# A change to a kernel

A Trainium2 kernel in Tile for eight cores. Each change is traced through the code before it is run; then its result is given, and at the end why.

## The inputs

From the reference program:

~~~python
D_MODEL = 1024
BATCH = 1
SEQ = 1024
DEPTH = 2
CHUNK = 64
Q_BLOCK = 128
N_MEM = 256
EPS = 1e-6
DA_HEADS = 4
DA_DIM = 64
DA_VDIM = 2 * DA_DIM
SB_HEADS = 4
SB_DIM = 64
MLA_HEADS = 4
MLA_NOPE = 64
MLA_ROPE = 32
MLA_V = 64
MLA_Q_RANK = 256
MLA_KV_RANK = 128
ROPE_THETA = 10000.0
NUM_BUCKETS = 32
MAX_DISTANCE = 128
MEM_HEADS = 4
MEM_DIM = 64
D_FF = 4 * D_MODEL
MIX_WIDTH = DA_HEADS * DA_VDIM + SB_HEADS * SB_DIM + MLA_HEADS * MLA_V
IN_SIZES = (DA_HEADS * 2 * DA_DIM, DA_HEADS * 2 * DA_DIM, DA_HEADS * DA_VDIM,
            SB_HEADS * SB_DIM, SB_HEADS * SB_DIM, SB_HEADS * SB_DIM,
            MLA_Q_RANK, MLA_KV_RANK, MLA_ROPE)
IN_COLS = sum(IN_SIZES)
kernel_name = "hybrid_chunk_causal_diff_sb_mla_trunk"
~~~

The reference program's inputs, by name, type and shape, before any split over the cores:

~~~text
x: bfloat16 [1, 1024, 1024]
mem: bfloat16 [1, 256, 1024]
rel_bias: bfloat16 [32, 8]
mix_norm_g: bfloat16 [2, 1024]
w_in: bfloat16 [2, 1024, 2720]
da_q_norm_g: bfloat16 [2, 64]
da_k_norm_g: bfloat16 [2, 64]
da_lambda: bfloat16 [2, 4, 64]
da_subln_g: bfloat16 [2, 128]
sb_out_g: bfloat16 [2, 64]
mla_cq_norm_g: bfloat16 [2, 256]
mla_ckv_norm_g: bfloat16 [2, 128]
w_mla_uq: bfloat16 [2, 256, 384]
w_mla_ukv: bfloat16 [2, 128, 512]
mla_q_norm_g: bfloat16 [2, 96]
mla_k_norm_g: bfloat16 [2, 96]
mla_out_g: bfloat16 [2, 64]
w_out: bfloat16 [2, 1024, 1024]
memx_norm_g: bfloat16 [2, 1024]
mem_norm_g: bfloat16 [2, 1024]
w_mem_q: bfloat16 [2, 1024, 256]
w_mem_kv: bfloat16 [2, 1024, 512]
mem_q_norm_g: bfloat16 [2, 64]
mem_k_norm_g: bfloat16 [2, 64]
w_mem_o: bfloat16 [2, 256, 1024]
ffn_norm_g: bfloat16 [2, 1024]
w_ff1: bfloat16 [2, 1024, 4096]
w_ff2: bfloat16 [2, 4096, 1024]
~~~

## The kernel

This version passes the check below. Parts that the changes do not touch are left out, as marked.

~~~python
import math
from contextlib import ExitStack
import ml_dtypes
import numpy as np
import concourse.bass as bass
from concourse import mybir
F = mybir.dt.float32
B = mybir.dt.bfloat16
H = mybir.dt.float16
FR = mybir.dt.float32r
ACT = mybir.ActivationFunctionType
ALU = mybir.AluOpType
AX = mybir.AxisListType.X
ALL = [list(range(8))]
ROWS = ("core_a", "core_b", "hbm")
EPS = 1e-6
NEG = -1.0e9
L = 2
NW = 6
# ... lines 20 to 60 left out
def kernel(tc, ins, outs):
    nc = tc.nc
    V, S, G, T = nc.vector, nc.scalar, nc.gpsimd, nc.tensor
# ... lines 64 to 68 left out
    with ExitStack() as es:
        C = es.enter_context(tc.tile_pool(name="const", bufs=1))
        WP = es.enter_context(tc.tile_pool(name="wts", bufs=NW))
        W2 = es.enter_context(tc.tile_pool(name="wsm", bufs=1))
        A = es.enter_context(tc.tile_pool(name="act", bufs=1))
        R2 = es.enter_context(tc.tile_pool(name="rot", bufs=2))
        PS = es.enter_context(tc.psum_pool(name="ps", bufs=4))
        PB = es.enter_context(tc.psum_pool(name="pb", bufs=2))
        D = es.enter_context(tc.tile_pool(name="dram", bufs=1, space=bass.MemoryType.DRAM))
        def ps(shape=None, dt=F):
            return PS.tile(shape or [128, 512], dt, name="ps")
        def big():
            return PB.tile([128, 1024], F, name="big")
        S.preload_act_table_set("natural_log_exp_and_others")
        x = C.tile([128, 1024], F, name="x")
        xb = A.tile([128, 1024], B, name="xb", tag="xo")
        nc.sync.dma_start(out=xb[:], in_=ins["x"][0])
        comb = A.tile([128, 11 * 128], B, name="comb", tag="y")
        nc.sync.dma_start(out=comb[:], in_=com_t[:])
        gslot = {}
        def gain_rows(gt, o, at, name, src, n, rep=1):
            if rep == 1:
                G.dma_start(out=gt[at:at + n, :], in_=src)
            else:
                for i in range(rep):
                    G.dma_start(out=gt[at:at + n, 64 * i:64 * i + 64], in_=src)
# ... lines 95 to 101 stand in the diff
        at = gain_rows(growA, 0, at, "cq", ins["mla_cq_norm_g"][:, :].rearrange("l (k p) -> (l k) p", p=128), 4)
        at = gain_rows(growA, 0, at, "ckv", ins["mla_ckv_norm_g"][:, :], 2)
        win0 = ins["w_in"][0].rearrange("(k p) n -> p k n", p=128)
        def load_in_part(win, wi, ids):
            for i in ids:
                wi[i] = wload(win[:, :, i * 512:min(2720, i * 512 + 512)], (8, min(512, 2720 - i * 512)))
        def load_lat(l):
            wuq = W2.tile([128, 2, 384], B, name="wuq")
            nc.sync.dma_start(out=wuq[:], in_=ins["w_mla_uq"][l].rearrange("(k p) n -> p k n", p=128))
# ... lines 111 to 122 stand in the diff
        pid = nc.sync.partition_id()
        half = nc.sync.snap(pid & 1)
        rope = C.tile([128, 33], F, name="rope")
# ... lines 126 to 140 stand in the diff
            o = ro[0]
            ro[0] += w
            S.dma_start(out=rows[:, o:o + w], in_=ins[key][:, :].rearrange("l n -> (l n)").partition_broadcast(128))
            return rowf[:, o:o + w].rearrange("p (l n) -> p l n", l=layers)
        gdq = rows_bc("da_q_norm_g", 64)
# ... lines 146 to 169 stand in the diff
            pg = ps()
            T.transpose(pg[:, 0:n], gf[:], identf[0:n, 0:n])
            V.tensor_copy(out=gcol[:, o:o + n], in_=pg[:, 0:n])
        gain_cols(growA, 32, 0, "om")
        def gc(name, l, n, per=None):
            o = gslot[name] + l * (per or n)
# ... lines 176 to 181 stand in the diff
            S.activation(t[:, 0:w], ss, ACT.Ln, scale=1.0 / n, bias=epsc[:, 0:1])
# ... lines 183 to 192 stand in the diff
            sv = sq[:, 0:gn * dn].rearrange("p (g d) -> p g d", g=gn)
            S.activation(sv, src3, ACT.Square)
            ss = R2.tile([128, 16], F, name="gss")
            V.reduce_sum(out=ss[:, 0:gn], in_=sv, axis=AX)
            r = R2.tile([128, 16], F, name="grs")
            rsq(r[:, 0:gn], ss[:, 0:gn], dn)
            return r
        def bc(r, gn, dn):
            return r[:, 0:gn].unsqueeze(2).to_broadcast([128, gn, dn])
        def transT(src, n, gain, hl=None, base=0, tag="h"):
            hi, lo = hl or (A.tile([128, 8, 128], B, name="hi_" + tag), A.tile([128, 8, 128], B, name="lo_" + tag))
            for c in range(0, n, 4):
                m = min(4, n - c)
                p = ps()
                for i in range(m):
                    T.transpose(p[:, i * 128:i * 128 + 128], src[:, (c + i) * 128:(c + i + 1) * 128], ident)
                pv = p[:, 0:m * 128].rearrange("p (a b) -> p a b", a=m)
                gv = gain[:, c:c + m].unsqueeze(2).to_broadcast([128, m, 128])
                o = slice(base + c, base + c + m)
                V.tensor_tensor(out=hi[:, o], in0=pv, in1=gv, op=ALU.mult)
                hf = R2.tile([128, 4, 128], F, name="hf", tag="gsq")
                for i in range(m):
                    S.activation(hf[:, i], p[:, i * 128:i * 128 + 128], ACT.Copy, scale=gain[:, c + i:c + i + 1])
                V.tensor_tensor(out=lo[:, o], in0=hf[:, 0:m], in1=hi[:, o], op=ALU.subtract)
            return hi, lo
        def mm2(p, hl, nk, w, first=True, last=True, base=0):
            for k0 in range(0, nk, 4):
                for i in range(2):
                    for k in range(k0, min(k0 + 4, nk)):
                        T.matmul(p, hl[i][:, base + k], w(k), start=(first and k == 0 and i == 0), stop=(last and i == 1 and k == nk - 1))
        def split16(src, hi, lo):
            S.copy(out=hi, in_=src)
            V.tensor_tensor(out=lo, in0=src, in1=hi, op=ALU.subtract)
        def alltoall(dst, src, pat="R p S f -> S p R f"):
# ... lines 227 to 233 stand in the diff
                cc.remote_dma_broadcast_einops(dst, src, remote_sem=recv, repeat=pat)
# ... lines 235 to 240 stand in the diff
        V.memset(k2[64:68], 1.0)
        V.memset(q2[64:128], 0.0)
        memK = C.tile([128, 4, 256], F, name="memK")
        memV = C.tile([128, 4, 2, 128], H, name="memV")
        def load_in(l):
            wi = [None] * 6
            win = ins["w_in"][l].rearrange("(k p) n -> p k n", p=128)
            load_in_part(win, wi, (5, 4))
            wl = load_lat(l)
            load_in_part(win, wi, (0, 1, 3, 2))
            return (wi,) + wl
        li = [0.8 - 0.6 * math.exp(-0.3 * l) for l in range(L)]
# ... lines 253 to 255 left out
        def setup_bias():
            relw = relb[:].to_broadcast([32, 128])
            drs = []
            for v in range(2):
                p = ps()
# ... lines 261 to 285 left out
        def memory_kv():
            nkvf = C.tile([128, 1], F, name="nkvf")
            V.tensor_scalar(out=nkvf[:], in0=kvf, scalar1=-1.0, scalar2=1.0, op0=ALU.mult, op1=ALU.add)
            moutk = A.tile([128, 256], F, name="moutk")
            moutv = A.tile([128, 256], H, name="moutv")
            mf2 = A.tile([128, 2, 1024], F, name="mf", tag="t9")
            for t in range(2):
                mf = mf2[:, t]
                G.tensor_copy(out=mf, in_=memb[:, t])
                r = row_rstd(memb[:, t], 1024)
                hl = transT(mf, 8, gc("memn", 0, 8), hl=(A.tile([128, 8, 128], B, name="hi_m", tag="acc"), A.tile([128, 8, 128], B, name="lo_m", tag="qq")))
                p = ps()
                mm2(p[:, 0:128], hl, 8, lambda k: wmk[:, k])
                kv = R2.tile([128, 2, 64], F, name="mkv")
                S.activation(kv[:].rearrange("p a b -> p (a b)"), p[:, 0:128], ACT.Copy, scale=r[:])
                rg = grp_rstd(kv[:], 2, 64)
                kn = R2.tile([128, 2, 64], F, name="mkn")
                V.tensor_tensor(out=kn[:], in0=kv[:], in1=bc(rg, 2, 64), op=ALU.mult)
                V.tensor_tensor(out=kn[:], in0=kn[:], in1=gek[:].to_broadcast([128, 2, 64]), op=ALU.mult)
                V.tensor_scalar(out=kn[:], in0=kn[:], scalar1=kvf, scalar2=None, op0=ALU.mult)
                V.scalar_tensor_tensor(out=kn[:], in0=kv[:], scalar=nkvf[:], in1=kn[:], op0=ALU.mult, op1=ALU.add)
                knw = kn[:].rearrange("p a b -> p (a b)")
                V.tensor_copy(out=moutv[:, t * 128:t * 128 + 128], in_=knw)
# ... lines 309 to 323 stand in the diff
                V.tensor_copy(out=t[:, 4:6], in_=gc("sbo", l, 1).to_broadcast([128, 2]))
                V.tensor_copy(out=t[:, 6:8], in_=gc("mlo", l, 1).to_broadcast([128, 2]))
                gy.append(t)
            V.tensor_scalar(out=gffn[:], in0=gcol[:, gslot["ffn"]:gslot["ffn"] + 16], scalar1=0.125, scalar2=None, op0=ALU.mult)
        comr = C.tile([128, 3 * 128], FR, name="comr")
        G.tensor_copy(out=comr[:], in_=comb[:, 0:384])
        eye4 = C.tile([4, 4, 128], H, name="eye4")
        G.tensor_copy(out=eye4[:].rearrange("p a b -> p (a b)"), in_=comb[0:4, 896:1408])
        identr, trir, onesr = comr[:, 0:128], comr[:, 128:256], comr[:, 256:384]
        tabr = C.tile([128, 768], FR, name="tabr")
        G.tensor_copy(out=tabr[:], in_=tabf0[:, 0:768])
        sel = C.tile([128, 2], F, name="sel")
        V.tensor_copy(out=sel[:], in_=tabf0[:, 768:770])
# ... lines 337 to 346 stand in the diff
            r1 = row_rstd(x[:], 1024)
            r1q = R2.tile([128, 1], F, name="r1q")
            V.tensor_scalar(out=r1q[:], in0=r1[:], scalar1=0.125, scalar2=None, op0=ALU.mult)
            hl = transT(x[:], 8, gc("mix", l, 8))
            stA = A.tile([128, 8, 256], H, name="stA", tag="t4a")
            stS = A.tile([128, 8, 256], H, name="stS", tag="t4b")
            stB = A.tile([96, 8, 256], F, name="stB", tag="t8a")
            stC = A.tile([128, 8, 516], H, name="stC", tag="t8b")
            rB = A.tile([100, 8, 256], F, name="rB", tag="rB")
            rC = A.tile([128, 8, 516], H, name="rC", tag="rC")
            G.memset(rB[96:100, :, 128:256], 1.0)
            if l == 0:
                drs = setup_bias()
            G.memset(stC[:, :, 128:130], 1.0)
            G.memset(stC[:, :, 450:452], 1.0)
            def proj(i):
                n = min(512, 2720 - i * 512)
                p = ps()
                mm2(p[:, 0:n], hl, 8, lambda k: wi[i][:, k])
                return p
            def units16(tg, dst):
                st = R2.tile([128, 8, 128], H, name="hl16")
                split16(tg, st[:, :, 0:64], st[:, :, 64:128])
                pp = PS.tile([128, 8, 128], H, name="ps")
# ... lines 371 to 373 left out
            def unit_dst(st):
                def go(pp, qk):
                    S.copy(out=st[:, 0:4, qk * 128:qk * 128 + 128], in_=pp[:, 0:4])
                    V.tensor_copy(out=st[:, 4:8, qk * 128:qk * 128 + 128], in_=pp[:, 4:8])
                return go
            def normed(p, qk):
                t = R2.tile([128, 8, 64], F, name="pr")
                S.activation(t[:].rearrange("p a b -> p (a b)"), p[:], ACT.Copy, scale=r1[:])
                rg = grp_rstd(t[:], 8, 64)
                tn = R2.tile([128, 8, 64], F, name="prn")
                V.tensor_tensor(out=tn[:], in0=t[:], in1=bc(rg, 8, 64), op=ALU.mult)
                gg = (gdq if qk == 0 else gdk)[:, l].unsqueeze(1).to_broadcast([128, 8, 64])
                V.tensor_tensor(out=tn[:], in0=tn[:], in1=gg, op=ALU.mult)
                return tn
            def values(src, scale, o, w, lo_o):
                vf = R2.tile([128, 4, 128], F, name="vf", tag="sp")[:, :, 0:w]
                if scale is None:
                    S.copy(out=vf, in_=src)
                else:
                    S.activation(vf, src, ACT.Copy, scale=scale)
                ch = stC[:, :, o:o + w].rearrange("p (h m) t -> p h m t", m=2)
                cl = stC[:, :, lo_o:lo_o + w].rearrange("p (h m) t -> p h m t", m=2)
                V.tensor_copy(out=ch[:, :, 0], in_=vf)
# ... lines 397 to 402 stand in the diff
            S.activation(lat[:, 256:416], p5[:, 0:160], ACT.Copy, scale=r1[:])
            S.activation(lat[:, 0:256], p4[:, 256:512], ACT.Copy, scale=r1[:])
            p0 = proj(0)
            latn = A.tile([128, 384], F, name="latn")
            rq = row_rstd(lat[:, 0:256], 256)
            V.tensor_scalar(out=latn[:, 0:256], in0=lat[:, 0:256], scalar1=rq[:], scalar2=None, op0=ALU.mult)
            rk = row_rstd(lat[:, 256:384], 128)
            V.tensor_scalar(out=latn[:, 256:384], in0=lat[:, 256:384], scalar1=rk[:], scalar2=None, op0=ALU.mult)
            gl3 = A.tile([128, 3], F, name="gl3")
            V.tensor_copy(out=gl3[:, 0:2], in_=gc("cq", l, 2))
            V.tensor_copy(out=gl3[:, 2:3], in_=gc("ckv", l, 1))
            values(p4[:, 0:256].rearrange("p (h t) -> p h t", h=4), r1[:], 258, 64, 322)
# ... lines 415 to 417 left out
            pk = ps()
            mm2(pk[:], lh, 1, lambda k: wukv[:, k], base=2)
            pq = ps()
            mm2(pq[:, 0:384], lh, 2, lambda k: wuq[:, k])
            units16(t0[:], lambda pp: unit_dst(stA)(pp, 0))
# ... lines 423 to 439 left out
            t = R2.tile([128, 8, 64], F, name="pr")
# ... lines 441 to 444 left out
            def dst(pp):
                sv = stS[:].rearrange("p (h c) f -> p h c f", c=2)
# ... lines 447 to 453 left out
            for qk in range(2):
                t = mt[qk]
                rg = grp_rstd(t[:], 4, 96)
                tn = R2.tile([128, 4, 96], F, name="mqn", tag="prn")
                V.tensor_tensor(out=tn[:], in0=t[:], in1=bc(rg, 4, 96), op=ALU.mult)
                gg = gmq if qk == 0 else gmk
                V.tensor_tensor(out=tn[:], in0=tn[:], in1=gg[:, l].unsqueeze(1).to_broadcast([128, 4, 96]), op=ALU.mult)
                cosb = rope[:, 0:16].unsqueeze(1).to_broadcast([128, 4, 16])
                sinb = rope[:, 16:32].unsqueeze(1).to_broadcast([128, 4, 16])
                rt = R2.tile([128, 4, 4, 16], F, name="rt", tag="sp")
                x1, x2 = tn[:, :, 64:80], tn[:, :, 80:96]
# ... lines 465 to 469 left out
                V.tensor_tensor(out=x2, in0=rt[:, 2], in1=rt[:, 3], op=ALU.add)
                p2 = ps()
                for h in range(4):
                    T.transpose(p2[0:96, h * 128:h * 128 + 128], tn[:, h], ident)
                sv = stB[:, :, qk * 128:qk * 128 + 128].rearrange("p (h m) t -> p h m t", m=2)
# ... lines 475 to 483 stand in the diff
            wmq = wmem[:, 0:2048].rearrange("p (a b) -> p a b", a=8)
            wmo = wmem[:, 2048:4096].rearrange("p (a b) -> p a b", a=2)
            nc.sync.dma_start(out=wmq, in_=ins["w_mem_q"][l].rearrange("(k p) n -> p k n", p=128))
            nc.sync.dma_start(out=wmo, in_=ins["w_mem_o"][l].rearrange("(k p) n -> p k n", p=128))
            w1v = ins["w_ff1"][l].rearrange("(k p) n -> p k n", p=128)
            w2v = ins["w_ff2"][l].rearrange("(c k p) n -> c p k n", p=128, k=8)
            def load1(c, pool=None, tag=None):
                return wload(w1v[:, :, c * 512:c * 512 + 512], (8, 512), pool, tag)
            def load2(hh, c, pool=None, tag=None):
                return wload(w2v[c][:, :, hh * 512:hh * 512 + 512], (8, 512), pool, tag)
            w1s = [load1(c) for c in range(3)]
# ... lines 495 to 501 stand in the diff
                n = b + 1
                p = big() if n > 4 else ps()
                for c in range(0, n, 4):
                    m = min(4, n - c)
                    has = max(0, (c + m) - max(c, n - 2))
                    T.matmul(p[:, c * 128:(c + m) * 128], qq[:, b], rDA[:, c:c + m, 128:256], start=True, stop=(has == 0))
# ... lines 508 to 511 left out
                V.reduce_max(out=mxA[:, b:b + 1], in_=p[:, 0:n * 128], axis=AX)
                if b % 4 == 3:
                    pt = ps()
                    T.transpose(pt[0:4, 0:128], mxA[:, b - 3:b + 1], ident)
                    V.tensor_tensor(out=q2[64:68, b - 3:b + 1], in0=pt[0:4, 0:128].unsqueeze(1).to_broadcast([4, 4, 128]), in1=eye4[:], op=ALU.mult)
            qs = A.tile([128, 4, 128], H, name="qs")
            ql = A.tile([64, 4, 128], H, name="ql")
            qt = R2.tile([128, 2, 4, 128], H, name="qt", tag="sp")
            V.tensor_scalar(out=qt[:, 0], in0=rSB[:, 0:8:2, 0:128], scalar1=sel[:, 0:1], scalar2=None, op0=ALU.mult)
            V.scalar_tensor_tensor(out=qt[:, 1], in0=rSB[:, 1:8:2, 0:128], scalar=sel[:, 1:2], in1=qt[:, 0], op0=ALU.mult, op1=ALU.add)
# ... lines 522 to 524 left out
            acc = A.tile([128, 512], FR, name="acc")
            AT = [None] * 4
            ATA = A.tile([128, 20 * 128], H, name="ATA", tag="t8a")
            def sb_pair(p):
# ... lines 529 to 531 left out
                rl_ = ql[:, p:4].rearrange("p a b -> p (a b)")
# ... lines 533 to 537 left out
                zm = R2.tile([128, 2, 512], FR, name="zm", bufs=1)[:, :, 0:n]
                V.tensor_scalar(out=zm, in0=zp, scalar1=0.0, scalar2=None, op0=ALU.max)
                na = R2.tile([128, 2, 512], F, name="na")[:, :, 0:n]
                V.scalar_tensor_tensor(out=na, in0=zm.bitcast(F), scalar=-2.0, in1=zp, op0=ALU.mult, op1=ALU.add)
                S.activation(na, na, ACT.Exp)
                lg = R2.tile([128, 2, 512], FR, name="lg", bufs=1)[:, :, 0:n]
                S.activation(lg, na, ACT.Ln, bias=1.0)
                for src in (zm, lg):
                    for e in range(2):
                        T.matmul(zp[:, e], trir, src[:, e], start=False, stop=False, skip_group_check=True)
                    T.matmul(zp[:, 0], onesr, src[:, 1], start=False, stop=False, skip_group_check=True)
                if p < 3:
                    for e in range(2):
# ... lines 551 to 563 stand in the diff
                AT[p] = a
            ptoff = [sum(8 - u for u in range(t)) for t in range(8)]
            PT = A.tile([128, 36 * 128], H, name="PT", tag="t9")
            def da_exp(c):
                for t in range(4 * c + 4):
                    b0 = max(t, 4 * c)
                    m = 4 * c + 4 - b0
                    p = ps()
                    T.matmul(p[:, 0:m * 128], rDA[:, t, 128:256], qq[:, b0:b0 + m].rearrange("p a b -> p (a b)"), start=True, stop=False)
                    near = [b for b in (t, t + 1) if b0 <= b < b0 + m]
                    T.matmul(p[:, 0:m * 128], k2[:, t], q2[:, b0:b0 + m].rearrange("p a b -> p (a b)"), start=False, stop=(not near))
                    if near:
                        o = (near[0] - t) * 128
                        T.matmul(p[:, (near[0] - b0) * 128:(near[-1] - b0 + 1) * 128], identr, dT[:, o:o + len(near) * 128], start=False, stop=True)
# ... lines 578 to 584 stand in the diff
            r2M = A.tile([128, 8, 64], F, name="r2M", tag="qq")
            def da_pv(b):
                p = ps()
                for t in range(b + 1):
                    o = (ptoff[t] + b - t) * 128
                    T.matmul(p[:, 0:130], PT[:, o:o + 128], rC[:, t, 0:130], start=(t == 0), stop=False)
                    T.matmul(p[:, 0:128], PT[:, o:o + 128], rC[:, t, 130:258], start=False, stop=(t == b))
                ri = R2.tile([128, 1], F, name="ri")
                V.reciprocal(out=ri[:], in_=p[:, 128:129])
                S.activation(stD[:, b], p[:, 0:128], ACT.Copy, scale=ri[:])
            sb_pair(3)
            da_exp(0)
            sb_pair(2)
            da_exp(1)
# ... lines 599 to 604 stand in the diff
            qt2 = R2.tile([96, 4, 128], F, name="qt2", tag="sp")
            V.tensor_scalar(out=qt2[:], in0=rB[0:96, 0:8:2, 0:128], scalar1=sel[0:96, 0:1], scalar2=None, op0=ALU.mult)
            V.scalar_tensor_tensor(out=qm[0:96], in0=rB[0:96, 1:8:2, 0:128], scalar=sel[0:96, 1:2], in1=qt2[:], op0=ALU.mult, op1=ALU.add)
            mxB = A.tile([128, 4], F, name="mxB")
            for j in range(4):
                n = 2 * j + 2
                p = big() if n > 4 else ps()
                for c in range(0, n, 4):
                    m = min(4, n - c)
                    last = c + m == n
                    T.matmul(p[:, c * 128:(c + m) * 128], qm[0:96, j], rB[0:96, c:c + m, 128:256], start=True, stop=not last)
                    if last:
                        T.matmul(p[:, (n - 2) * 128:n * 128], identr, tabr[:, 256:512], start=False, stop=True)
                V.reduce_max(out=mxB[:, j:j + 1], in_=p[:, 0:n * 128], axis=AX)
            pt = ps()
            T.transpose(pt[0:4, 0:128], mxB[:], ident)
            V.tensor_tensor(out=qm[96:100], in0=pt[0:4, 0:128].unsqueeze(1).to_broadcast([4, 4, 128]), in1=eye4[:], op=ALU.mult)
            for j in range(4):
                p = ps()
# ... lines 624 to 632 left out
            MTA = A.tile([128, 20 * 128], H, name="MTA", tag="t8b")
            for t in range(8):
# ... lines 635 to 637 left out
                p = ps()
                T.matmul(p[:, 0:n], rB[0:100, t, 128:256], qm[:, j:4].rearrange("p a b -> p (a b)"), start=True, stop=False)
# ... lines 640 to 642 left out
                S.activation(a, p[:, 0:n], ACT.Exp)
                MT.append(a)
            for j in range(4):
                p = ps()
                for t in range(2 * j + 2):
                    a = MT[t][:, (j - t // 2) * 128:(j - t // 2 + 1) * 128]
                    T.matmul(p[:, 0:66], a, rC[:, t, 386:452], start=(t == 0), stop=False)
                    T.matmul(p[:, 0:64], a, rC[:, t, 452:516], start=False, stop=(t == 2 * j + 1))
                ri = R2.tile([128, 1], F, name="ri")
# ... lines 652 to 659 stand in the diff
            def out_part(k0, nk, first, last):
                transT(y[:, k0 * 128:(k0 + nk) * 128], nk, gy[l][:, k0:k0 + nk], hl=hl, base=k0)
                for hh in range(2):
                    mm2(po[:, hh * 512:hh * 512 + 512], hl, nk, lambda k: wo[(k0 + k) // 4][:, (k0 + k) % 4, hh * 512:hh * 512 + 512],
                        first=first, last=last, base=k0)
            rv = r2D[:].rearrange("p (h m) f -> p h m f", m=2)
            yd = y[:, 0:512].rearrange("p (h f) -> p h f", h=4)
            V.scalar_tensor_tensor(out=yd, in0=rv[:, :, 1], scalar=nlam[l][:], in1=rv[:, :, 0], op0=ALU.mult, op1=ALU.add)
            rg = grp_rstd(yd, 4, 128)
            V.tensor_tensor(out=yd, in0=yd, in1=bc(rg, 4, 128), op=ALU.mult)
            out_part(0, 4, True, False)
            for z, r2 in ((0, r2S), (1, r2M)):
                rv = r2[:].rearrange("p (h m) f -> p h m f", m=2)
                yz = y[:, 512 + 256 * z:768 + 256 * z].rearrange("p (h f) -> p h f", h=4)
                V.tensor_tensor(out=yz, in0=rv[:, :, 0], in1=rv[:, :, 1], op=ALU.add)
                rg = grp_rstd(yz, 4, 64)
                V.tensor_tensor(out=yz, in0=yz, in1=bc(rg, 4, 64), op=ALU.mult)
# ... lines 677 to 740 stand in the diff
            w2s = [load2(0, 0), load2(0, 1), load2(0, 2), load2(0, 3), load2(1, 0, A, "t9"), load2(1, 1, A, "t8a"), load2(1, 2, A, "rB"), load2(1, 3, A, "rC")]
            for c in range(8):
                w1 = w1s[c]
                p = ps()
                for i in range(4):
# ... lines 746 to 748 left out
                rl = R2.tile([128, 512], F, name="rl", tag="sp")
                S.activation(rl[:], p[:], ACT.Relu)
                V.tensor_tensor(out=fv, in0=rl[:], in1=rl[:], op=ALU.mult)
            if l + 1 < L:
                wnext = load_in(l + 1)
            for hh in range(2):
                po = ps()
                for c in range(4):
                    for k in range(8):
                        T.matmul(po[:], fT[:, 8 * c + k], w2s[4 * hh + c][:, k], start=(c == 0 and k == 0), stop=(c == 3 and k == 7))
# ... lines 759 to 768 left out
~~~

## The check

Each version is built for the chip and then run in the instruction-level simulator with its race detector on. The run must end, and the outputs must be finite and agree with the reference within bounds. A version can fail by a data race, a semaphore race, a deadlock, NaN or inf, wrong values, a read of memory that it has not written, or a refusal by the build. The simulator fills memory that was never written with NaN and refuses most reads of bytes that still belong to an earlier tile. Tile gives a tile its slot at its first write; tiles of one tag take their slots in the order in which the code first writes them, while other ready work may be reordered; a deadlock over slots is found when the kernel is built.

## Change 1, to the kernel above

~~~diff
--- before.py
+++ after.py
@@ -95,7 +95,7 @@
             gslot[name] = o + at
             return at + n
         growA = A.tile([32, 128], B, name="growA", tag="qs")
-        growB = A.tile([38, 128], B, name="growB", tag="ql")
+        growB = A.tile([40, 128], B, name="growB", tag="ql")
         V.memset(growA[:], 0.0)
         at = gain_rows(growA, 0, 0, "mix", ins["mix_norm_g"][:, :].rearrange("l (k p) -> (l k) p", p=128), 16)
         at = gain_rows(growA, 0, at, "memn", ins["mem_norm_g"][:, :].rearrange("l (k p) -> (l k) p", p=128), 8)
@@ -111,12 +111,20 @@
             wukv = W2.tile([128, 1, 512], B, name="wukv")
             nc.sync.dma_start(out=wukv[:, 0], in_=ins["w_mla_ukv"][l])
             return wuq, wukv
+        def after(ins, other):
+            if other is not None:
+                tc.add_manual_dep(ins.ins, other.name, mybir.DependencyInfo(mybir.DependencyClass.Sync, mybir.DependencyReason.DATA))
+        gate = [None]
         def wload(view, shape, pool=None, tag=None):
             t = (pool or WP).tile([128, 4096], B, name="w", tag=tag or "w")
             n = shape[0] * shape[1]
             v = t[:, 0:n].rearrange("p (a b) -> p a b", a=shape[0])
-            nc.sync.dma_start(out=v, in_=view)
+            after(nc.sync.dma_start(out=v, in_=view), gate[0])
             return v
+        wmk = A.tile([128, 8, 128], B, name="wmk", tag="mq")
+        memb = A.tile([128, 2, 1024], B, name="memb", tag="t8a")
+        nc.sync.dma_start(out=memb[:], in_=ins["mem"][0].rearrange("(t p) d -> p t d", p=128))
+        nc.sync.dma_start(out=wmk[:], in_=ins["w_mem_kv"][0].rearrange("(k p) n -> p k n", p=128))
         wi0 = [None] * 6
         load_in_part(win0, wi0, (5, 4))
         wlat0 = load_lat(0)
@@ -126,15 +134,10 @@
         nc.sync.dma_start(out=rope[:], in_=rope_t[bass.ds(pid * 128, 128), :])
         tabf0 = A.tile([128, 770], B, name="tabf0", tag="pm")
         nc.sync.dma_start(out=tabf0[:], in_=half_t[bass.ds(half, 1), :, :].rearrange("o p f -> p (o f)"))
-        load_in_part(win0, wi0, (0,))
-        wmk = A.tile([128, 8, 128], B, name="wmk", tag="mq")
-        memb = A.tile([128, 2, 1024], B, name="memb", tag="t8a")
-        nc.sync.dma_start(out=memb[:], in_=ins["mem"][0].rearrange("(t p) d -> p t d", p=128))
-        nc.sync.dma_start(out=wmk[:], in_=ins["w_mem_kv"][0].rearrange("(k p) n -> p k n", p=128))
-        load_in_part(win0, wi0, (1, 3, 2))
+        load_in_part(win0, wi0, (0, 1, 3, 2))
         wnext = (wi0,) + wlat0
-        rows = R2.tile([128, 1344], B, name="rows", tag="zm", bufs=1)
-        rowf = C.tile([128, 832], F, name="rowf")
+        rows = R2.tile([128, 1216], B, name="rows", tag="zm", bufs=1)
+        rowf = C.tile([128, 704], F, name="rowf")
         ro = [0]
         def rows_bc(key, n, layers=L):
             w = layers * n
@@ -146,24 +149,24 @@
         gdk = rows_bc("da_k_norm_g", 64)
         gmq = rows_bc("mla_q_norm_g", 96)
         gmk = rows_bc("mla_k_norm_g", 96)
-        geq = rows_bc("mem_q_norm_g", 64)
         gek = rows_bc("mem_k_norm_g", 64, layers=1)
         relb = C.tile([32, 1], B, name="relb")
         S.dma_start(out=relb[:], in_=ins["rel_bias"][:, :])
         ohs = R2.tile([32, 2, 384], B, name="ohs", tag="lg", bufs=1)
         G.dma_start(out=ohs[:], in_=oh_t[:])
-        lm0 = rows[:, 832:1344].rearrange("p (l a b) -> p l a b", l=L, a=4)
-        G.dma_start(out=rows[:, 832:1344], in_=ins["da_lambda"][:, :, :].rearrange("l a b -> (l a b)").partition_broadcast(128))
+        lm0 = rows[:, 704:1216].rearrange("p (l a b) -> p l a b", l=L, a=4)
+        G.dma_start(out=rows[:, 704:1216], in_=ins["da_lambda"][:, :, :].rearrange("l a b -> (l a b)").partition_broadcast(128))
         at = gain_rows(growB, 32, 0, "sub", ins["da_subln_g"][:, :], 2)
         at = gain_rows(growB, 32, at, "sbo", ins["sb_out_g"][:, :], 2, 2)
         at = gain_rows(growB, 32, at, "mlo", ins["mla_out_g"][:, :], 2, 2)
+        at = gain_rows(growB, 32, at, "meq", ins["mem_q_norm_g"][:, :], 2, 2)
         at = gain_rows(growB, 32, at, "memx", ins["memx_norm_g"][:, :].rearrange("l (k p) -> (l k) p", p=128), 16)
         at = gain_rows(growB, 32, at, "ffn", ins["ffn_norm_g"][:, :].rearrange("l (k p) -> (l k) p", p=128), 16)
         V.tensor_copy(out=x[:], in_=xb[:])
         identf = C.tile([128, 128], F, name="identf")
         V.tensor_copy(out=identf[:], in_=comb[:, 0:128])
         ident = identf[:]
-        gcol = C.tile([128, 70], F, name="gcol")
+        gcol = C.tile([128, 72], F, name="gcol")
         def gain_cols(gt, n, o, tag):
             gf = A.tile([n, 128], F, name="growf", tag=tag)
             V.tensor_copy(out=gf[:], in_=gt[:])
@@ -176,6 +179,7 @@
             return gcol[:, o:o + n]
         epsc = C.tile([128, 1], F, name="epsc")
         V.memset(epsc[:], EPS)
+        pin = tc.keep_in_program_order
         def rsq(out, ss, n):
             t = R2.tile([128, 16], F, name="rsqt")
             w = ss.shape[-1]
@@ -183,10 +187,19 @@
             S.activation(out, t[:, 0:w], ACT.Exp, scale=-0.5)
         def row_rstd(src, n):
             junk = R2.tile([128, 1024], B, name="junk", bufs=1)
-            ss = R2.tile([128, 1], F, name="ss")
-            S.activation(junk[:, 0:n], src, ACT.Square, accum_out=ss[:])
+            ss = R2.tile([128, 2], F, name="ss")
             r = R2.tile([128, 1], F, name="rstd")
-            rsq(r[:], ss[:], n)
+            t = R2.tile([128, 1], F, name="rsqt1")
+            if n < 1024:
+                S.activation(junk[:, 0:n], src, ACT.Square, accum_out=ss[:, 0:1])
+                S.activation(t[:], ss[:, 0:1], ACT.Ln, scale=1.0 / n, bias=epsc[:, 0:1])
+            else:
+                for i in range(2):
+                    S.activation(junk[:, i * 512:i * 512 + 512], src[:, i * 512:i * 512 + 512], ACT.Square, accum_out=ss[:, i:i + 1])
+                b = R2.tile([128, 1], F, name="rsqb")
+                V.tensor_scalar(out=b[:], in0=ss[:, 0:1], scalar1=1.0 / n, scalar2=EPS, op0=ALU.mult, op1=ALU.add)
+                S.activation(t[:], ss[:, 1:2], ACT.Ln, scale=1.0 / n, bias=b[:, 0:1])
+            S.activation(r[:], t[:], ACT.Exp, scale=-0.5)
             return r
         def grp_rstd(src3, gn, dn):
             sq = R2.tile([128, 512], F, name="gsq")
@@ -227,7 +240,9 @@
             with tc.collective(replica_groups=ALL, shared_outs=[dst], sems=1) as cc:
                 (recv,) = cc.sems
                 cc.remote_dma_broadcast_einops(dst, src, remote_sem=recv, rearrange=pat)
+                sent = nc.cur_bb.bb.instructions[-1]
                 cc.wait_inc(recv, 16, acquire=[dst])
+            return sent
         def allgather(dst, src, pat):
             with tc.collective(replica_groups=ALL, shared_outs=[dst], sems=1) as cc:
                 (recv,) = cc.sems
@@ -235,6 +250,10 @@
                 cc.wait_inc(recv, 16, acquire=[dst])
         rDA = C.tile([128, 8, 256], H, name="rDA")
         rSB = C.tile([128, 8, 256], H, name="rSB")
+        ind2 = C.tile([128, 2], F, name="ind2")
+        V.memset(ind2[:], 0.0)
+        V.memset(ind2[0:64, 0:1], 1.0)
+        V.memset(ind2[64:128, 1:2], 1.0)
         k2 = C.tile([128, 8, 128], H, name="k2")
         q2 = C.tile([128, 8, 128], H, name="q2")
         V.memset(k2[64:128], 0.0)
@@ -309,15 +328,17 @@
                 p2 = ps()
                 T.transpose(p2[:, 0:128], knw, ident)
                 V.tensor_copy(out=moutk[:, t * 128:t * 128 + 128], in_=p2[:, 0:128])
-            mallk = A.tile([128, 8, 256], F, name="mallk", tag="t9")
-            allgather(mallk[:], moutk[:], "R p f -> S p R f")
+            return moutk, moutv
+        def memory_ag(moutk, moutv):
+            mallk = WP.tile([128, 4096], B, name="w")[:].bitcast(F).rearrange("p (r f) -> p r f", r=8)
+            allgather(mallk, moutk[:], "R p f -> S p R f")
             mallv = A.tile([128, 8, 256], H, name="mallv", tag="t4b")
             allgather(mallv[:], moutv[:], "R p f -> S p R f")
             for ll in range(2):
-                G.tensor_copy(out=memK[:, 2 * ll:2 * ll + 2], in_=mallk[:, 4 * ll:4 * ll + 2])
+                V.tensor_scalar(out=memK[:, 2 * ll:2 * ll + 2], in0=mallk[:, 4 * ll:4 * ll + 2], scalar1=gc("meq", ll, 1), scalar2=0.125, op0=ALU.mult, op1=ALU.mult)
                 G.tensor_copy(out=memV[:, 2 * ll:2 * ll + 2].rearrange("p a b c -> p a (b c)"), in_=mallv[:, 4 * ll + 2:4 * ll + 4])
         def setup_cols():
-            gain_cols(growB, 38, 32, "omT")
+            gain_cols(growB, 40, 32, "omT")
             for l in range(L):
                 t = C.tile([128, 8], F, name=f"gy{l}")
                 V.tensor_scalar(out=t[:, 0:4], in0=gc("sub", l, 1).to_broadcast([128, 4]), scalar1=1.0 - li[l], scalar2=None, op0=ALU.mult)
@@ -337,10 +358,9 @@
         identh = C.tile([128, 128], H, name="identh")
         V.tensor_copy(out=identh[:], in_=ident)
         kvf = rope[:, 32:33]
-        V.tensor_copy(out=rowf[:], in_=rows[:, 0:832])
+        V.tensor_copy(out=rowf[:], in_=rows[:, 0:704])
         V.tensor_scalar(out=rowf[:, 0:128], in0=rowf[:, 0:128], scalar1=0.125, scalar2=None, op0=ALU.mult)
         V.tensor_scalar(out=rowf[:, 256:448], in0=rowf[:, 256:448], scalar1=96 ** -0.5, scalar2=None, op0=ALU.mult)
-        V.tensor_scalar(out=rowf[:, 640:768], in0=rowf[:, 640:768], scalar1=0.125, scalar2=None, op0=ALU.mult)
         gffn = C.tile([128, 16], F, name="gffn")
         for l in range(L):
             wi, wuq, wukv = wnext
@@ -397,6 +417,8 @@
                 V.tensor_tensor(out=cl[:, :, 0], in0=vf, in1=ch[:, :, 0], op=ALU.subtract)
                 V.tensor_copy(out=ch[:, :, 1], in_=ch[:, :, 0])
                 V.tensor_copy(out=cl[:, :, 1], in_=cl[:, :, 0])
+            if l == 0:
+                mout = memory_kv()
             p5 = proj(5)
             p4 = proj(4)
             lat = A.tile([128, 416], F, name="lat", tag="qm")
@@ -475,9 +497,7 @@
                 src = p2[0:96, :].rearrange("p (h t) -> p h t", h=4)
                 S.copy(out=sv[:, :, 0], in_=src)
                 V.tensor_copy(out=sv[:, :, 1], in_=src)
-            alltoall(rB[0:96], stB[:])
-            if l == 0:
-                memory_kv()
+            gate[0] = alltoall(rB[0:96], stB[:])
             dS, dT = datab
             wo = [wload(ins["w_out"][l, i * 512:i * 512 + 512].rearrange("(k p) n -> p k n", p=128), (4, 1024)) for i in range(2)]
             wmem = WP.tile([128, 4096], B, name="w")
@@ -495,7 +515,7 @@
             qq = A.tile([128, 8, 128], H, name="qq")
             V.tensor_copy(out=qq[0:64], in_=rDA[0:64, :, 0:128])
             V.tensor_copy(out=qq[64:128], in_=rDA[0:64, :, 0:128])
-            G.tensor_copy(out=k2[0:64], in_=rDA[0:64, :, 128:256])
+            V.tensor_copy(out=k2[0:64], in_=rDA[0:64, :, 128:256])
             V.tensor_copy(out=q2[0:64], in_=rDA[64:128, :, 0:128])
             mxA = A.tile([128, 8], F, name="mxA")
             for b in range(8):
@@ -551,13 +571,13 @@
                         T.matmul(zp[:, e, 128:n], onesr, acc[:, (p + 1) * 128:512], start=False, stop=True, skip_group_check=True)
                 if p > 0:
                     s1 = R2.tile([128, 2, 512], F, name="s1", tag="na")[:, :, 0:n]
-                    G.tensor_tensor(out=s1, in0=zm.bitcast(F), in1=lg.bitcast(F), op=ALU.add)
+                    pin(G.tensor_tensor(out=s1, in0=zm.bitcast(F), in1=lg.bitcast(F), op=ALU.add))
                     if p == 3:
-                        G.tensor_tensor(out=acc[:, 384:512], in0=s1[:, 0], in1=s1[:, 1], op=ALU.add)
+                        pin(G.tensor_tensor(out=acc[:, 384:512], in0=s1[:, 0], in1=s1[:, 1], op=ALU.add))
                     else:
-                        G.tensor_tensor(out=s1[:, 0], in0=s1[:, 0], in1=s1[:, 1], op=ALU.add)
-                        G.tensor_tensor(out=acc[:, (p + 1) * 128:512], in0=acc[:, (p + 1) * 128:512].bitcast(F), in1=s1[:, 0, 128:n], op=ALU.add)
-                        G.tensor_copy(out=acc[:, p * 128:p * 128 + 128], in_=s1[:, 0, 0:128])
+                        pin(G.tensor_tensor(out=s1[:, 0], in0=s1[:, 0], in1=s1[:, 1], op=ALU.add))
+                        pin(G.tensor_tensor(out=acc[:, (p + 1) * 128:512], in0=acc[:, (p + 1) * 128:512].bitcast(F), in1=s1[:, 0, 128:n], op=ALU.add))
+                        pin(G.tensor_copy(out=acc[:, p * 128:p * 128 + 128], in_=s1[:, 0, 0:128]))
                 o = sum(2 * (4 - u) for u in range(p)) * 128
                 a = ATA[:, o:o + 2 * n].rearrange("p (e f) -> p e f", e=2)
                 S.activation(a, zp, ACT.Exp)
@@ -578,7 +598,6 @@
                     o = (ptoff[t] + b0 - t) * 128
                     S.activation(PT[:, o:o + m * 128], p[:, 0:m * 128], ACT.Exp)
             stD = A.tile([128, 8, 128], F, name="stD", tag="t4a")
-            r2D = A.tile([128, 8, 128], F, name="r2D", tag="t4b")
             stS2 = A.tile([128, 8, 64], F, name="stS2", tag="hi_l")
             r2S = A.tile([128, 8, 64], F, name="r2S", tag="acc")
             stM2 = A.tile([128, 8, 64], F, name="stM2", tag="lo_l")
@@ -599,6 +618,9 @@
             sb_pair(1)
             for b in range(8):
                 da_pv(b)
+            if l == 0:
+                memory_ag(*mout)
+            r2D = A.tile([128, 8, 128], F, name="r2D", tag="t4b")
             alltoall(r2D[:], stD[:])
             sb_pair(0)
             qm = A.tile([100, 4, 128], F, name="qm")
@@ -652,8 +674,9 @@
                 V.reciprocal(out=ri[:], in_=p[:, 64:65])
                 for i in range(2):
                     V.tensor_scalar(out=stM2[:, 2 * j + i], in0=p[:, 0:64], scalar1=ri[:], scalar2=sel[:, i:i + 1], op0=ALU.mult, op1=ALU.mult)
-            alltoall(r2M[:], stM2[:])
+            gate[0] = alltoall(r2M[:], stM2[:])
             w1s += [load1(3, A, "t9"), load1(4, A, "t8a"), load1(5, A, "rB"), load1(6, A, "rC"), load1(7)]
+            gate[0] = None
             y = A.tile([128, 1024], F, name="y")
             hl = (A.tile([128, 8, 128], B, name="hi_h"), A.tile([128, 8, 128], B, name="lo_h"))
             po = big()
@@ -677,64 +700,74 @@
                 out_part(4 + 2 * z, 2, False, z == 1)
             for hh in range(2):
                 V.tensor_tensor(out=x[:, hh * 512:hh * 512 + 512], in0=x[:, hh * 512:hh * 512 + 512], in1=po[:, hh * 512:hh * 512 + 512], op=ALU.add)
-            r1 = row_rstd(x[:], 1024)
             hl = transT(x[:], 8, gc("memx", l, 8))
+            junk = R2.tile([128, 1024], B, name="junk", bufs=1)
+            ss = R2.tile([128, 2], F, name="ss")
+            for i in range(2):
+                S.activation(junk[:, i * 512:i * 512 + 512], x[:, i * 512:i * 512 + 512], ACT.Square, accum_out=ss[:, i:i + 1])
+            e2 = R2.tile([128, 1], F, name="e2")
+            V.tensor_tensor(out=e2[:], in0=ss[:, 0:1], in1=ss[:, 1:2], op=ALU.add)
+            V.tensor_scalar(out=e2[:], in0=e2[:], scalar1=EPS / 1024, scalar2=EPS * EPS, op0=ALU.mult, op1=ALU.add)
             p = ps()
-            mm2(p[:, 0:256], hl, 8, lambda k: wmq[:, k])
-            t = R2.tile([128, 8, 64], F, name="pr")
-            S.activation(t[:, 0:4].rearrange("p a b -> p (a b)"), p[:, 0:256], ACT.Copy, scale=r1[:])
-            rg = grp_rstd(t[:, 0:4], 4, 64)
-            tn = R2.tile([128, 8, 64], F, name="prn")
-            V.tensor_tensor(out=tn[:, 0:4], in0=t[:, 0:4], in1=bc(rg, 4, 64), op=ALU.mult)
-            V.tensor_tensor(out=tn[:, 0:4], in0=tn[:, 0:4], in1=geq[:, l].unsqueeze(1).to_broadcast([128, 4, 64]), op=ALU.mult)
-            p2 = ps()
-            for i in range(2):
-                T.transpose(p2[:, i * 128:i * 128 + 128], tn[:, 2 * i:2 * i + 2].rearrange("p a b -> p (a b)"), ident)
+            for hb in range(2):
+                for k0 in (0, 4):
+                    for i in range(2):
+                        for k in range(k0, k0 + 4):
+                            T.matmul(p[:, hb * 128:hb * 128 + 128], wmq[:, k, hb * 128:hb * 128 + 128], hl[i][:, k], start=(k == 0 and i == 0), stop=(k == 7 and i == 1))
             mq = A.tile([128, 2, 128], F, name="mq")
-            S.copy(out=mq[:].rearrange("p a b -> p (a b)"), in_=p2[:, 0:256])
-            sp_ = [ps(), ps(), ps(), ps()]
+            V.tensor_copy(out=mq[:].rearrange("p a b -> p (a b)"), in_=p[:, 0:256])
+            sq = R2.tile([128, 2, 128], F, name="sqm", tag="sp")
+            S.activation(sq[:].rearrange("p a b -> p (a b)"), p[:, 0:256], ACT.Square)
+            sp_ = [ps(), ps()]
             for h in range(4):
                 o = 64 * (h % 2)
-                T.matmul(sp_[h][:, 0:256], mq[o:o + 64, h // 2], memK[o:o + 64, 2 * l + h // 2], start=True, stop=True)
+                T.matmul(sp_[h // 2][:, (h % 2) * 256:(h % 2) * 256 + 256], mq[o:o + 64, h // 2], memK[o:o + 64, 2 * l + h // 2], start=True, stop=True)
+            pss = ps()
+            for hb in range(2):
+                T.matmul(pss[:, 2 * hb:2 * hb + 2], sq[:, hb], ind2[:], start=True, stop=True)
+            rg = R2.tile([128, 4], F, name="rg4")
+            S.activation(rg[:], pss[:, 0:4], ACT.Ln, scale=1.0 / 64, bias=e2[:, 0:1])
+            S.activation(rg[:], rg[:], ACT.Exp, scale=-0.5)
             mx = R2.tile([128, 4], F, name="mx")
             sm = R2.tile([128, 4], F, name="sm")
             pm = A.tile([128, 4, 256], H, name="pm")
+            dg = A.tile([128, 4, 128], H, name="dg")
             for h in range(4):
-                V.reduce_max(out=mx[:, h:h + 1], in_=sp_[h][:, 0:256], axis=AX)
-                V.tensor_scalar(out=mx[:, h:h + 1], in0=mx[:, h:h + 1], scalar1=-1.0, scalar2=None, op0=ALU.mult)
-                S.activation(pm[:, h], sp_[h][:, 0:256], ACT.Exp, bias=mx[:, h:h + 1], accum_out=sm[:, h:h + 1])
-            V.reciprocal(out=sm[:], in_=sm[:])
-            pp = PS.tile([128, 8, 128], H, name="ps")
+                sv = sp_[h // 2][:, (h % 2) * 256:(h % 2) * 256 + 256]
+                V.reduce_max(out=mx[:, h:h + 1], in_=sv, axis=AX)
+                V.scalar_tensor_tensor(out=mx[:, h:h + 1], in0=mx[:, h:h + 1], scalar=-1.0, in1=rg[:, h:h + 1], op0=ALU.mult, op1=ALU.mult)
+                S.activation(pm[:, h], sv, ACT.Exp, scale=rg[:, h:h + 1], bias=mx[:, h:h + 1], accum_out=sm[:, h:h + 1])
+            pp = big()[:].rearrange("p (a b) -> p a b", a=8)
             pmT = A.tile([128, 8, 128], H, name="pmT", tag="qq")
             for h in range(4):
+                V.reciprocal(out=sm[:, h:h + 1], in_=sm[:, h:h + 1])
+                V.tensor_scalar(out=dg[:, h], in0=identh[:], scalar1=sm[:, h:h + 1], scalar2=None, op0=ALU.mult)
                 for i in range(2):
-                    T.transpose(pp[:, h * 2 + i], pm[:, h, i * 128:i * 128 + 128], identh[:])
-            S.copy(out=pmT[:, 0:4], in_=pp[:, 0:4])
-            V.tensor_copy(out=pmT[:, 4:8], in_=pp[:, 4:8])
+                    T.matmul(pp[:, h * 2 + i], pm[:, h, i * 128:i * 128 + 128], dg[:, h], start=True, stop=True)
+                if h % 2 == 1:
+                    S.copy(out=pmT[:, 2 * h - 2:2 * h], in_=pp[:, 2 * h - 2:2 * h])
+                    V.tensor_copy(out=pmT[:, 2 * h:2 * h + 2], in_=pp[:, 2 * h:2 * h + 2])
             po = ps()
             for h in range(4):
                 for i in range(2):
-                    T.matmul(po[:, h * 64:h * 64 + 64], pmT[:, h * 2 + i], memV[:, 2 * l + h // 2, i, (h % 2) * 64:(h % 2) * 64 + 64], start=(i == 0), stop=(i == 1))
-            om = A.tile([128, 4, 64], H, name="om")
-            V.tensor_tensor(out=om[:], in0=po[:, 0:256].rearrange("p (a b) -> p a b", a=4), in1=bc(sm, 4, 64), op=ALU.mult)
-            pp = PS.tile([128, 8, 128], H, name="ps")
-            for i in range(2):
-                T.transpose(pp[:, i], om[:, 2 * i:2 * i + 2].rearrange("p a b -> p (a b)"), identh[:])
+                    T.matmul(po[:, h * 128:h * 128 + 128], memV[:, 2 * l + h // 2, i], pmT[:, h * 2 + i], start=(i == 0), stop=(i == 1))
             omT = A.tile([128, 2, 128], H, name="omT")
-            V.tensor_copy(out=omT[:], in_=pp[:, 0:2])
+            pov = po[:].rearrange("p (a m b) -> p a m b", a=2, m=2)
+            S.copy(out=omT[0:64], in_=pov[0:64, :, 0])
+            V.tensor_copy(out=omT[64:128], in_=pov[64:128, :, 1])
             po = big()
             for hh in range(2):
                 for k in range(2):
                     T.matmul(po[:, hh * 512:hh * 512 + 512], omT[:, k], wmo[:, k, hh * 512:hh * 512 + 512], start=(k == 0), stop=(k == 1))
                 V.tensor_tensor(out=x[:, hh * 512:hh * 512 + 512], in0=x[:, hh * 512:hh * 512 + 512], in1=po[:, hh * 512:hh * 512 + 512], op=ALU.add)
             r1 = row_rstd(x[:], 1024)
-            xn = A.tile([128, 1024], F, name="y")
+            dr_ = R2.tile([128, 128], F, name="dgr", tag="sp")
+            V.tensor_scalar(out=dr_[:], in0=ident, scalar1=r1[:], scalar2=None, op0=ALU.mult)
             h3 = A.tile([128, 8, 128], H, name="h3", tag="hi_h")
             for c in range(2):
-                S.activation(xn[:, c * 512:c * 512 + 512], x[:, c * 512:c * 512 + 512], ACT.Copy, scale=r1[:])
                 p = ps()
                 for i in range(4):
-                    T.transpose(p[:, i * 128:i * 128 + 128], xn[:, (4 * c + i) * 128:(4 * c + i + 1) * 128], ident)
+                    T.matmul(p[:, i * 128:i * 128 + 128], x[:, (4 * c + i) * 128:(4 * c + i + 1) * 128], dr_[:], start=True, stop=True)
                 V.tensor_tensor(out=h3[:, 4 * c:4 * c + 4], in0=p[:].rearrange("p (a b) -> p a b", a=4),
                                 in1=gffn[:, 8 * l + 4 * c:8 * l + 4 * c + 4].unsqueeze(2).to_broadcast([128, 4, 128]), op=ALU.mult)
             fT = A.tile([128, 32, 128], H, name="fT", tag="t8b")
~~~

### Trace

1. Hunks in order.
- growB goes from 38 to 40 rows (tag "ql").
- `after`/`gate` add a Sync dependency to `wload`. The loads of wmk (tag mq) and memb (t8a) move earlier, and the w_in order changes.
- rows shrinks to 1216 and rowf to 704. geq is dropped, a "meq" gain row is added, and gcol becomes 72 wide.
- `row_rstd` sums squares in two halves. `alltoall` returns its send instruction. ind2 is new.
- `memory_kv` is split. Its compute moves before `proj(5)`. `memory_ag` runs after da_pv, with mallk in WP tag "w" and mallv in t4b. r2D (t4b) is allocated after it.
- The k2 copy moves to V, and the acc updates are pinned.
- Memory attention is rewritten: transposed q, two score tiles instead of four, pss, dg, pp in `big()`, transposed po. h3 comes from a matmul with a diagonal.

2. Gain counts. growB rows are sub 2 + sbo 2 + mlo 2 + meq 2 + memx 16 + ffn 16 = 40, and growA holds 32, so gcol is 32 + 40 = 72. The meq row repeats 64 values twice, so `gc("meq", ll, 1)` is a [128,1] column matching two heads of 64. rowf is 128+128+192+192+64 = 704, and lambda takes 704 to 1216, which is 512 wide. These close.

3. Is gcol written before `memory_ag` reads meq? The call to `setup_cols` is left out. However growB holds tag "ql", and `ql` is a tile of that tag used in `sb_pair`, before `memory_ag`. With bufs=1, `gain_cols(growB, 40, 32, "omT")` must read growB before ql replaces it. The columns likely precede `memory_ag` in the code.

4. Early `memory_kv`. It uses hi_m (acc), lo_m (qq), mf (t9), memb (t8a) and wmk (mq). The later owners acc, qq, PT, stB and mq are all written further down. stB is allocated earlier by `A.tile`, but it takes its slot at its first write, in the MLA loop, after memb's last read. moutk and moutv have their own tags. This closes.

5. mallk in WP, counted. NW = 6. Layer 0 fills six slots with wi, all released after the projections. Then wo 2 + wmem 1 + w1s 3 = 6 are live. mallk is the seventh, and the first slot to come free is wo[0]'s, after `out_part(0, 4, True, False)`.
That call needs r2D, and r2D needs mallv released in t4b. mallv needs only its own allgather and the G copy to memV; memK is read only after out_part. So the data and slot edges are mallv, r2D, out_part, wo[0] free, mallk, memK, with no closed loop. A loop closes only if collectives must keep program order, which puts mallk's gather ahead of mallv's. The printed code sets no such order, and other ready work may be reordered. This stays an open risk of deadlock. mallk's size fits: 4096 bf16 = 2048 fp32 = 8 × 256.

6. Next tile of tag "w": load1(7) comes after mallk, and wo[1] and wmem are released later by compute that does not read load1(7). No further cycle appears.

7. The gate. wo, wmem and w1s wait on the rB send; load1(3) to load1(7) wait on the r2M send. Neither send reads those weights, and no cycle through the gate is seen here. Whether `instructions[-1]` is the send cannot be read here. The tile dependencies remain either way.

8. `row_rstd` at 1024: b = ss0/n + EPS, then Ln(ss1/n + b), then Exp(-0.5·). The value is unchanged. Both accumulator columns are written before their reads. At n = 256 or 128 the old form remains.

9. Memory q. `p` receives wmq^T h in two single-bank groups at columns 0 and 128. The hb=0 group is finished before the hb=1 start, and the Trainium skill's PSUM page says a start clears bits, not data. r1 is dropped: q/sqrt(mean(q²) + EPS/r1²) with EPS/r1² = EPS·ss/1024 + EPS², and e2 is exactly that. pss puts tokens on partitions and heads at columns 2hb..2hb+1, matching rg. ind2 is memset in full. The values agree.

10. Scores, by hand:
`T.matmul(sp_[h // 2][:, (h % 2) * 256:...], mq[o:o + 64, h // 2], memK[o:o + 64, ...])`, o = 64·(h % 2).
- h=0: rows 0-63, row tile 0, bank of sp_[0], columns 0-255.
- h=1: rows 64-127, row tile 64, the same bank, columns 256-511.
- h=2 and h=3 repeat this in sp_[1].

Each output covers all 128 partitions, hence all four quadrants. Does queue order separate h=0 from h=1? The Trainium skill's TensorE page says matmuls on different row groups run concurrently, starting about 4 ns apart. Its PSUM page says two TensorE writes from different row tiles of one tiling mode into one bank × quadrant raise `PSUM_COLLISION`, and software must synchronise them. Tile gives two TensorE instructions queue order only, and its exception is this very case. The removed line `sp_ = [ps(), ps(), ps(), ps()]` gave each head its own bank; the new `sp_ = [ps(), ps()]` does not. Nothing between h=0 and h=1 waits. The suspicion holds: a PSUM bank conflict in both layers.

11. Remaining attention. dg is diag(1/sm), and pm^T·dg is the normalised transpose. pp is fp32 over two banks, with heads 0 and 1 in the first and 2 and 3 in the second. po columns h·128 hold both heads' feature rows. `pov[0:64, :, 0]` and `pov[64:128, :, 1]` pick the right halves, shape [64, 2, 128]. K is 128 throughout, so no row tiling arises there.

12. PS use: p, sp_ ×2 and pss make four slots. p is read by mq and sq, which need no later ps tile, so no slot loop forms. `x` against `dr_` is fp32 with both operands in SBUF: x_block^T·diag(r1), the scaled transpose.

13. pin and the k2 copy: the pinned G operations read only SBUF and keep their code order. `V.tensor_copy` of rDA to k2 starts at partition 0 on both sides.

14. Weighing. The arithmetic is consistent. The deadlock in step 5 depends on an order that is not printed; were it enforced, the build would fail first. The row-tile pair in step 10 follows from the printed lines on any schedule that keeps the two adjacent matmuls together, and the old code had separate banks there. The forecast is a PSUM bank conflict at the score matmuls of layer 0, with the slot deadlock as the next possibility.

Verdict before the run: it fails with a data race (chance of passing: 30 in 100).

### Result

The version deadlocked.

~~~text
concourse.bass_interp.DeadlockException: Deadlock detected!
Tile w_1084 (needed by I-1085, InstRemoteDMABroadcastHostgenTriggerAnt from kernel.py::247) is waiting for a slot of tag 'w' (without tag= or offset=, a tile's tag is its name) of pool 'wts' (bufs=6); all of that tag's slots are held by w_765, w_767, w_769, w_772, w_774, w_776.
If the tiles on a line above must be live at the same time, raise bufs= for their tag or give some of them another tag.
Core 0, ins I-1087, InstRemoteDMABroadcastHostgenTriggerAnt from kernel.py::249 deadlocked waiting for instruction I-1085, InstRemoteDMABroadcastHostgenTriggerAnt from kernel.py::247 to complete in instruction I-1087
Core 0, ins I-1088, InstRemoteWaitInc from kernel.py::250 deadlocked waiting for instruction I-1087, InstRemoteDMABroadcastHostgenTriggerAnt from kernel.py::249 to complete in instruction I-1088
Core 0, ins I-1088, InstRemoteWaitInc from kernel.py::250 deadlocked waiting for instruction I-1085, InstRemoteDMABroadcastHostgenTriggerAnt from kernel.py::247 to start in instruction I-1088
Core 0, ins I-1090, InstRemoteDMABroadcastHostgenTriggerAnt from kernel.py::247 deadlocked waiting for instruction I-1088, InstRemoteWaitInc from kernel.py::250 to start in instruction I-1090
Core 0, ins I-1091, InstRegisterAlu from kernel.py::247 deadlocked waiting for instruction I-1087, InstRemoteDMABroadcastHostgenTriggerAnt from kernel.py::249 to start in instruction I-1091
Core 0, ins I-1092, InstRemoteDMABroadcastHostgenTriggerAnt from kernel.py::249 deadlocked waiting for instruction I-1090, InstRemoteDMABroadcastHostgenTriggerAnt from kernel.py::247 to complete in instruction I-1092
Core 0, ins I-1093, InstRemoteWaitInc from kernel.py::250 deadlocked waiting for instruction I-1092, InstRemoteDMABroadcastHostgenTriggerAnt from kernel.py::249 to complete in instruction I-1093
Core 0, ins I-1093, InstRemoteWaitInc from kernel.py::250 dead
~~~

## Trying a fix

Step 5 found it: w_1084 is mallk, I-1085 to I-1088 its gather; I-1090, mallv's, awaits I-1088's start, the missing order. The message is cut before r2D. mallk needs another slot: t9, free after da_pv. Step 10's bank sharing, a separate slip, is mended by grouping heads by row tile.

~~~diff
--- before.py
+++ after.py
@@ -331,6 +331,6 @@
             return moutk, moutv
         def memory_ag(moutk, moutv):
-            mallk = WP.tile([128, 4096], B, name="w")[:].bitcast(F).rearrange("p (r f) -> p r f", r=8)
-            allgather(mallk, moutk[:], "R p f -> S p R f")
+            mallk = A.tile([128, 8, 256], F, name="mallk", tag="t9")
+            allgather(mallk[:], moutk[:], "R p f -> S p R f")
             mallv = A.tile([128, 8, 256], H, name="mallv", tag="t4b")
             allgather(mallv[:], moutv[:], "R p f -> S p R f")
@@ -722,5 +722,5 @@
             for h in range(4):
                 o = 64 * (h % 2)
-                T.matmul(sp_[h // 2][:, (h % 2) * 256:(h % 2) * 256 + 256], mq[o:o + 64, h // 2], memK[o:o + 64, 2 * l + h // 2], start=True, stop=True)
+                T.matmul(sp_[h % 2][:, (h // 2) * 256:(h // 2) * 256 + 256], mq[o:o + 64, h // 2], memK[o:o + 64, 2 * l + h // 2], start=True, stop=True)
             pss = ps()
             for hb in range(2):
@@ -734,5 +734,5 @@
             dg = A.tile([128, 4, 128], H, name="dg")
             for h in range(4):
-                sv = sp_[h // 2][:, (h % 2) * 256:(h % 2) * 256 + 256]
+                sv = sp_[h % 2][:, (h // 2) * 256:(h // 2) * 256 + 256]
                 V.reduce_max(out=mx[:, h:h + 1], in_=sv, axis=AX)
                 V.scalar_tensor_tensor(out=mx[:, h:h + 1], in0=mx[:, h:h + 1], scalar=-1.0, in1=rg[:, h:h + 1], op0=ALU.mult, op1=ALU.mult)
~~~

In t9, mallk takes 8192 bytes per partition against PT's 9216, so the tag does not grow. It waits for PT's last read in da_pv and precedes load1(3, A, "t9"); neither predecessor needs r2D. Each score bank now receives one row tile, heads 0 and 2 or 1 and 3, in disjoint columns, with no extra bank. The remaining risk is a fault that the build stop hid, perhaps in the gate or the rewritten attention; it lowers the chance moderately. Chance of passing: 77 in 100.

The patched version passed the check.

The run confirms that no slot deadlock remains and that the values pass the check; the patched version was not run on a chip. The patch cures the fault. It gives up mallk's place in `wts`: mallk's gather now waits until PT's last readers have finished, and `load1(3, A, "t9")` waits for the copy into memK. The `sp_[h % 2]` hunks were not run alone, so the pass does not prove that they were needed.

## Why change 1 failed

A tile takes its slot at its first write, by the check's text, and the message shows that the two gathers kept code order. By the printed lines, since the message is cut before r2D, the first slot of the full tag lay behind r2D, and r2D behind mallv in `t4b`. Before the change mallk sat in pool A under `t9`, so it needed no `wts` slot.

The build stops while the instructions are being ordered, so no program exists and nothing reaches a chip.

The trace in hindsight. Step 5 counted the slots correctly, with mallk seventh of six and `wo[0]` first free, then left the cycle as only an open risk: "The printed code sets no such order, and other ready work may be reordered." It took that freedom to cover the two gathers without checking. The printed code already put `allgather(mallk, ...)` before `allgather(mallv[:], ...)`, and r2D behind mallv in `t4b`, so a single order edge closed the loop. A full tag whose first release lies behind a later collective deserved first rank.

Step 14 therefore ranked wrongly: it said that the build would fail first if that order were enforced, yet put the bank conflict of step 10 ahead of the deadlock, and the verdict named a data race. Step 7 also listed `wmem` under the gate: its two loads are plain `nc.sync.dma_start` calls that do not pass through `wload`, so they carry no gate of their own; the deadlock does not turn on this. Step 1 was wrong that the w_in order changes: the parts load as 5, 4, 0, 1, 3, 2 before and after, and only the loads of memb and wmk move ahead of them; the deadlock does not turn on this either.

The second fault, step 10, rests on the Trainium skill's pages on PSUM and TensorE: two row tiles write one bank × quadrant. No run tested its effect, since the failing version was never built. The patched version lacks it: `sp_[h % 2]` puts heads 0 and 2 (row tile 0) in one bank and heads 1 and 3 (row tile 64) in the other.

To carry over. When a buffer moves into a rotating tag, count the tiles live at its first write; if the tag is full, trace the first release and check whether it depends, through data, slots or a kept order, on anything that must come after that write. Here it was a later collective.
